# A change to a kernel

A Trainium2 kernel in raw Bass. Each change is traced through the code before it is run; then its result is given, and at the end why.

## The inputs

From the reference program:

~~~python
D_MODEL = 1024
BATCH = 1
SEQ = 512
DEPTH = 2
HEAD_DIM = 64
Q_BLOCK = 128
ROPE_THETA = 10000.0
NORM_EPS = 1e-6
FOX_HEADS = 6
FOX_WIDTH = FOX_HEADS * HEAD_DIM
FORGET_BIAS_LO = 1.0
FORGET_BIAS_HI = 4.0
DIL_HEADS = 6
DIL_WIDTH = DIL_HEADS * HEAD_DIM
DIL_PAIRS = ((128, 1), (512, 4), (2048, 16))
DIL_BLOCK = 128
MLA_HEADS = 4
MLA_Q_RANK = 256
MLA_KV_RANK = 256
MLA_NOPE_DIM = 64
MLA_ROPE_DIM = 32
MLA_V_DIM = 64
MLA_WIDTH = MLA_HEADS * MLA_V_DIM
N_BRANCHES = 3
IN_SIZES = (FOX_WIDTH, FOX_WIDTH, FOX_WIDTH, FOX_HEADS,
            DIL_WIDTH, DIL_WIDTH, DIL_WIDTH,
            MLA_Q_RANK, MLA_KV_RANK, MLA_ROPE_DIM,
            N_BRANCHES * D_MODEL)
IN_WIDTH = sum(IN_SIZES)
D_FF = 2816
N_EXPERTS = 8
TOP_K = 2
D_FF_EXPERT = 1408
N_DENSE = (DEPTH + 1) // 2
N_MOE = DEPTH // 2
PLE_DIM = 256
MAX_POS_OFFSET = 1024
kernel_name = "hybrid_fox_dilated_mla_moe_trunk"
~~~

The reference program's inputs, by name, type and shape:

~~~text
x: float32 [1, 512, 1024]
p: float32 [2, 1, 512, 256]
positions: int32 [1, 512]
mix_norm: float32 [2, 1024]
w_in: float32 [2, 1024, 5926]
b_forget: float32 [2, 6]
mla_q_norm: float32 [2, 256]
mla_kv_norm: float32 [2, 256]
w_uq: float32 [2, 256, 384]
w_ukv: float32 [2, 256, 512]
w_br_fox: float32 [2, 384, 1024]
w_br_dil: float32 [2, 384, 1024]
w_br_mla: float32 [2, 256, 1024]
w_out: float32 [2, 1024, 1024]
ffn_norm: float32 [2, 1024]
w_ffn_gate: float32 [1, 1024, 2816]
w_ffn_up: float32 [1, 1024, 2816]
w_ffn_down: float32 [1, 2816, 1024]
w_router: float32 [1, 1024, 8]
w_exp_gate: float32 [1, 8, 1024, 1408]
w_exp_up: float32 [1, 8, 1024, 1408]
w_exp_down: float32 [1, 8, 1408, 1024]
ple_norm: float32 [2, 1024]
w_ple_gate: float32 [2, 1024, 1024]
w_ple_proj: float32 [2, 256, 1024]
final_norm: float32 [1024]
~~~

## The kernel

This version passes the check below. Parts that the changes do not touch are left out, as marked.

~~~python
from contextlib import ExitStack, contextmanager
import numpy as np
import concourse.bass as bass
from concourse import mybir
F32 = mybir.dt.float32
F32R = mybir.dt.float32r
I32 = mybir.dt.int32
U32 = mybir.dt.uint32
ALU = mybir.AluOpType
ACT = mybir.ActivationFunctionType
P = 128
D = 1024
T = 512
DEPTH = 2
HD = 64
KC = D // P
# ... lines 17 to 22 left out
RANK = 256
# ... lines 24 to 42 left out
C_CKV = C_CQ + RANK
C_KR = C_CKV + RANK
C_GATES = C_KR + ROPE_M
K_IDENT, K_ONES, K_ROTD, K_ROTM = 0, P, 2 * P, 3 * P
K_BIAS = 4 * P
K_FREQ = K_BIAS + 2 * T
K_EPS, K_HALFPI = K_FREQ + 2, K_FREQ + 3
K_IOTA = K_FREQ + 4
K_BEFORE = K_IOTA + EXPERTS
# ... lines 52 to 58 stand in the diff
PI_C = float(np.float32(TWO_PI - PI_A - PI_B))
SIN_MAX = 3.1415925
ROUND_MAGIC = 1.5 * 2.0**23
DIL_PAIRS = ((128, 1), (512, 4), (2048, 16))
def constant_table():
    c = np.zeros((P, K_COLS), np.float32)
    c[:, K_IDENT:K_IDENT + P] = np.eye(P)
    c[:, K_ONES:K_ONES + P] = 1.0
    for base, width, half in ((0, HD, HD // 2), (HD, HD, HD // 2)):
# ... lines 68 to 85 left out
    c[:, K_HALFPI] = np.pi / 2
# ... lines 87 to 90 left out
class Tally:
    def __init__(self, sem, start=CREDIT):
        self.sem, self.base, self.k = sem, start, 0
    def add(self, n=1):
        self.k += n
    def inc(self):
        self.k += 1
        return 1
    def next(self, n=1):
        self.k += n
        return self.base + self.k
    def now(self, back=0):
        return self.base + (self.k - back)
class Tallies:
# ... lines 105 to 110 stand in the diff
        self.negd_landed = Tally(s["negd_landed"], 0)
        self.out_landed = Tally(s["out_landed"], 0)
        self.unit_done = Tally(s["unit_done"])
        self.x_turns = Tally(s["x_turns"])
        self.v_turns = Tally(s["v_turns"])
        self.p_turns = Tally(s["p_turns"])
        self.out_turns = Tally(s["out_turns"])
        self.norm_mm = Tally(s["norm_mm"])
        self.rot_done = Tally(s["rot_done"])
# ... lines 120 to 134 left out
        self.act_step = Tally(s["act_step"])
# ... lines 136 to 150 left out
        self.dve_step = Tally(s["dve_step"])
        self.raw_zeroed = Tally(s["raw_zeroed"])
        self.x_turned = Tally(s["x_turned"])
        self.ang_ready = Tally(s["ang_ready"])
        self.hf_ready = Tally(s["hf_ready"])
        self.hlo_ready = Tally(s["hlo_ready"])
        self.q_ready = Tally(s["q_ready"])
        self.rope_ready = Tally(s["rope_ready"])
# ... lines 159 to 214 left out
def build_trunk(nc, a, out):
    with ExitStack() as ctx:
# ... lines 217 to 228 left out
        const = sb("const", [P, K_COLS])
        gains = sb("gains", [P, 3 * DEPTH + 1, KC])
        gains_r = sb("gains_r", [P, 2 * DEPTH, RANK // P])
        b_forget = sb("b_forget", [FOX_HEADS, DEPTH])
        cos_d, sin_d = sb("cos_d", [P, T]), sb("sin_d", [P, T])
        cos_m, sin_m = sb("cos_m", [P, T]), sb("sin_m", [P, T])
        tmp = sb("tmp", [P, 4, T])
# ... lines 236 to 259 left out
        cq_raw = at("cq_raw", [P, 2, T], F32, at1)
        cn_hi = at("cn_hi", [P, 2, T], F32R, at1 + 4096)
        cn_lo = at("cn_lo", [P, 2, T], F32R, at1 + 8192)
        ckv_raw = at("ckv_raw", [P, 2, T], F32, at1 + 12288)
# ... lines 264 to 285 left out
        trig = at("trig", [P, 4, T], F32, at0 + 2048)
        ident = const[:, K_IDENT:K_IDENT + P]
        ones = const[:, K_ONES:K_ONES + P]
        rot_d = const[:, K_ROTD:K_ROTD + P]
        rot_m = const[0:QK_M, K_ROTM:K_ROTM + QK_M]
        ps = ctx.enter_context(nc.psum_tensor("ps", [P, 8, T], F32))
        def sem(name):
            return ctx.enter_context(nc.semaphore(name))
        w_landed0 = sem("w_landed0")
        w_landed1 = sem("w_landed1")
        e_landed0 = sem("e_landed0")
        e_landed1 = sem("e_landed1")
        e_landed2 = sem("e_landed2")
# ... lines 299 to 304 stand in the diff
        negd_landed = sem("negd_landed")
        out_landed = sem("out_landed")
        unit_done = sem("unit_done")
        x_turns = sem("x_turns")
        v_turns = sem("v_turns")
        p_turns = sem("p_turns")
        out_turns = sem("out_turns")
        norm_mm = sem("norm_mm")
        rot_done = sem("rot_done")
# ... lines 314 to 330 left out
        act_step = sem("act_step")
# ... lines 332 to 346 left out
        dve_step = sem("dve_step")
        raw_zeroed = sem("raw_zeroed")
        x_turned = sem("x_turned")
        ang_ready = sem("ang_ready")
        hf_ready = sem("hf_ready")
        hlo_ready = sem("hlo_ready")
        q_ready = sem("q_ready")
        rope_ready = sem("rope_ready")
# ... lines 355 to 380 left out
        cw_ready = sem("cw_ready")
        y_taken = sem("y_taken")
        y32_ready = sem("y32_ready")
        ylo_ready = sem("ylo_ready")
        moe_step = sem("moe_step")
        expert_act_ready = sem("expert_act_ready")
        tokens_added = sem("tokens_added")
        moe_done = sem("moe_done")
        lo_done = sem("lo_done")
# ... lines 390 to 396 stand in the diff
            rank_done=rank_done, htok_turned=htok_turned, gathered=gathered, sel_turned=sel_turned,
            cw_done=cw_done, y_turned=y_turned, scattered=scattered, hthi_ready=hthi_ready,
            hgeven_ready=hgeven_ready, yhi_ready=yhi_ready, hi_done=hi_done, act_step=act_step,
            sq_ready=sq_ready, root_ready=root_ready, hn_ready=hn_ready, raw_ready=raw_ready,
            k_ready=k_ready, sig_ready=sig_ready, mhi_ready=mhi_ready, ahi_ready=ahi_ready,
            exp_done=exp_done, pt_even=pt_even, ohi_ready=ohi_ready, fz_ready=fz_ready,
            phi_ready=phi_ready, pp_ready=pp_ready, share_ready=share_ready, dve_step=dve_step,
            raw_zeroed=raw_zeroed, x_turned=x_turned, ang_ready=ang_ready, hf_ready=hf_ready,
            hlo_ready=hlo_ready, q_ready=q_ready, rope_ready=rope_ready, v_ready=v_ready,
# ... lines 406 to 417 left out
        def rows(w, chunks):
            return w.rearrange("(c p) n -> p c n", c=chunks)
        block = ctx.enter_context(nc.Block())
        @block.sync
        def _(sp):
            t = Tallies(sems)
            loads = Tally(lo_done)
            landed = [t.w_landed0, t.w_landed1]
            slot = [0]
            def load(src, chunks, width):
                s = slot[0]
                sp.wait_ge(lo_done, loads.now(back=1))
                dst = w_raw[:, s, 0:chunks * width].rearrange("p (c n) -> p c n", c=chunks)
                sp.dma_start(dst, src).then_inc(landed[s].sem, 16)
                loads.add()
                slot[0] = 1 - s
            e_loads = Tally(expert_unit_done, RING)
            e_landed = [t.e_landed0, t.e_landed1, t.e_landed2, t.e_landed3, t.e_landed4, t.e_landed5]
            def load_expert(s, src, chunks, free=1):
                if free:
                    sp.wait_ge(expert_unit_done, e_loads.now(back=RING - free))
                sp.dma_start(ring[s][:, 0:chunks * P].rearrange("p (c n) -> p c n", c=chunks), src).then_inc(e_landed[s].sem, 16)
                e_loads.add()
# ... lines 441 to 447 stand in the diff
                for l in range(DEPTH):
                    for n, name in enumerate(("mix_norm", "ffn_norm", "ple_norm")):
                        sp.dma_start(gains[:, 3 * l + n, :], a[name][l].rearrange("(c p) -> p c", p=P)).then_inc(setup_landed, 16)
                    for n, name in enumerate(("mla_q_norm", "mla_kv_norm")):
                        sp.dma_start(gains_r[:, 2 * l + n, :], a[name][l].rearrange("(c p) -> p c", p=P)).then_inc(setup_landed, 16)
                sp.dma_start(gains[:, 3 * DEPTH, :], a["final_norm"].rearrange("(c p) -> p c", p=P)).then_inc(setup_landed, 16)
                sp.dma_start(b_forget[:], a["b_forget"].rearrange("l h -> h l")).then_inc(setup_landed, 16)
            sp.wait_ge(raw_zeroed, t.raw_zeroed.next())
            for l in range(DEPTH):
                w_in = a["w_in"][l]
                with turns(sp, 3, {loads: 2}) as j:
# ... lines 459 to 463 left out
                with turns(sp, 3, {loads: 2}) as j:
# ... lines 465 to 472 left out
                with turns(sp, KC, {loads: 4}) as m:
# ... lines 474 to 477 left out
                    sp.wait_ge(lo_done, loads.now(back=1))
                    at_chunk = 0
                    for n, src in branches:
                        dst = w_raw[:, s, at_chunk * P:(at_chunk + n) * P].rearrange("p (c n) -> p c n", c=n)
                        sp.dma_start(dst, src).then_inc(landed[s].sem, 16)
# ... lines 483 to 485 left out
                with turns(sp, KC // 2, {loads: 2}) as m:
                    for s in range(2):
                        load(cols(a["w_out"][l], KC, m * 2 * P + s * P), KC, P)
                sp.dma_start(p_tok[:], a["p"][l, 0].rearrange("(b p) d -> p b d", p=P)).then_inc(p_landed, 16)
                def expert(gate_w, up_w, down_w, col0=0):
                    with turns(sp, FB, {loads: 2}) as f:
                        load(cols(gate_w, KC, col0 + f * P), KC, P)
                        load(cols(up_w, KC, col0 + f * P), KC, P)
                    with turns(sp, KC // 2, {loads: 2}) as m:
# ... lines 495 to 505 left out
                if l % 2:
                    sp.wait_ge(tops_ready, t.tops_ready.next())
                    with turns(sp, ROUNDS, {e_loads: EXPERTS * EXPERT_UNITS}) as r:
                        with sp.If(sp.value_load(tops[0:1, bass.ds(r, 1)]) > 0):
                            with turns(sp, EXPERTS, {e_loads: EXPERT_UNITS}) as e:
                                pick = lambda w: w[l // 2, bass.ds(e, 1)].rearrange("o k n -> (o k) n")
                                gate_w, up_w, down_w = pick(a["w_exp_gate"]), pick(a["w_exp_up"]), pick(a["w_exp_down"])
                                with turns(sp, FB // 3, {e_loads: RING}) as f:
# ... lines 514 to 521 left out
                with turns(sp, KC // 2, {loads: 2}) as m:
                    for s in range(2):
                        load(cols(a["w_ple_gate"][l], KC, m * 2 * P + s * P), KC, P)
            for b in range(TB):
                sp.wait_ge(out_ready, t.out_ready.next(2))
                sp.dma_start(out[0, b * P:(b + 1) * P, :], x_tok[:, b, :]).then_inc(out_landed, 16)
            sp.wait_ge(out_landed, 16 * TB)
        @block.gpsimd
        def _(pool):
# ... lines 531 to 543 left out
            def attention(pairs, n_rows):
                pool.wait_ge(q_ready, t.q_ready.now())
                pool.wait_ge(k_ready, t.k_ready.now())
                pool.wait_ge(rope_ready, t.rope_ready.now())
# ... lines 548 to 562 left out
            for l in range(DEPTH):
# ... lines 564 to 575 left out
                t.rope_ready.add(6), t.v_ready.add(3), t.qrow_ready.add()
# ... lines 577 to 581 left out
                t.rope_ready.add(1 + MLA_HEADS), t.v_ready.add(4), t.k_ready.add(4)
# ... lines 583 to 600 left out
        def _(pe):
# ... lines 602 to 604 left out
            pe.nop().then_inc(x_turns, CREDIT)
# ... lines 606 to 624 left out
            def product(dst, s, cols, hi, lo, first=True, last=True):
                n, width = len(cols), dst.shape[0]
                for i, (c, k) in enumerate(cols):
                    wh, wl = w_hi[:, s, c:c + width], w_lo[:, s, c:c + width]
                    nc.tensor.matmul(dst, wh, hi[:, k, :], start=(first and i == 0), stop=False)
                    nc.tensor.matmul(dst, wh, lo[:, k, :], start=False, stop=False)
                    matmul = nc.tensor.matmul(dst, wl, hi[:, k, :], start=False, stop=(last and i == n - 1))
# ... lines 632 to 639 left out
            def first_units(banks, width=P):
                units = [next_unit() for _ in banks]
                for k in range(KC):
                    pe.wait_ge(hlo_ready, t.hlo_ready.next())
                    for bank, unit in zip(banks, units):
                        last = product(ps[:, bank, :], unit, [(k * width, k)], h_hi, h_lo, first=(k == 0), last=(k == KC - 1))
                        if k == KC - 1:
                            last.then_inc(unit_done, t.unit_done.inc())
            def norm_sums(chunks, bank=7):
                for k in range(chunks):
                    pe.wait_ge(sq_ready, t.sq_ready.next())
                    nc.tensor.matmul(ps[:, bank, :], ones, sq[:, k % 2, :], start=(k == 0), stop=(k == chunks - 1)).then_inc(norm_mm, t.norm_mm.inc())
            def turn(dst_bank, src):
                for b in range(TB):
                    last = nc.tensor.transpose(ps[:, dst_bank, b * P:(b + 1) * P], src[:, b * P:(b + 1) * P], ident)
# ... lines 655 to 667 left out
            def attention(pairs, n_rows):
# ... lines 669 to 711 left out
                    t.olo_ready.add()
                pe.wait_ge(rope_ready, t.rope_ready.now())
                pe.wait_ge(q_ready, t.q_ready.now())
                pe.wait_ge(k_ready, t.k_ready.now())
                scores(0, 0)
                with turns(pe, pairs - 1, {t.q_staged: 4, t.v_staged: 4, t.s_taken: 8, t.s_done: 8, t.p_ready: 8, t.pt_even: 4,
                                           t.pt_odd: 4, t.t_done: 8, t.pv_done: 2, t.olo_ready: 1}) as j:
                    pair(j, False)
                pair(pairs - 1, True)
# ... lines 721 to 727 stand in the diff
                for b in range(TB):
                    last = nc.tensor.transpose(ps[:, k % 2, b * P:(b + 1) * P], x_tok[:, b, k * P:(k + 1) * P], ident)
                last.then_inc(x_turns, t.x_turns.inc())
                t.x_turned.add()
            pe.wait_ge(x_turned, t.x_turned.now())
            for l in range(DEPTH):
                norm_sums(KC)
                pe.wait_ge(q_ready, t.q_ready.now())
                pe.wait_ge(k_ready, t.k_ready.now())
# ... lines 737 to 754 left out
                with turns(pe, 3, {t.lo_done: 2, t.unit_done: 2, t.raw_ready: 2, t.rot_done: 2, t.rope_ready: 2}):
# ... lines 756 to 758 left out
                    for s in range(2):
                        pe.wait_ge(raw_ready, t.raw_ready.next())
                        pe.wait_ge(rope_ready, t.rope_ready.now(back=s))
                        nc.tensor.matmul(ps[:, 2 + s, :], rot_d, tmp[:, s, :], start=True, stop=True).then_inc(rot_done, t.rot_done.inc())
                        t.rope_ready.add()
                pe.wait_ge(rope_ready, t.rope_ready.now())
                v_blocks(3)
                pe.wait_ge(v_ready, t.v_ready.now())
                pe.wait_ge(qrow_ready, t.qrow_ready.next())
# ... lines 768 to 777 stand in the diff
                    last = product(ps[0:QK_M, hd, :], s, [(k * MLA_HEADS * QK_M + hd * QK_M, k) for k in range(2)], cn_hi, cn_lo)
                last.then_inc(unit_done, t.unit_done.inc())
                for hd in range(MLA_HEADS):
                    pe.wait_ge(raw_ready, t.raw_ready.next())
# ... lines 782 to 788 stand in the diff
                    last = product(ps[:, hd, :], s, [(k * MLA_HEADS * P + hd * P, k) for k in range(2)], cn_hi, cn_lo)
                last.then_inc(unit_done, t.unit_done.inc())
                pe.wait_ge(rope_ready, t.rope_ready.now())
                for hd in range(MLA_HEADS):
                    pe.wait_ge(raw_ready, t.raw_ready.next())
                    if hd >= 2:
                        pe.wait_ge(v_ready, t.v_ready.now(back=1))
                    turn(4 + hd % 2, tmp[:, hd % 2, :]).then_inc(v_turns, t.v_turns.inc())
                    t.v_ready.add()
# ... lines 798 to 800 left out
                with turns(pe, KC, {t.lo_done: 4, t.unit_done: 4, t.sig_ready: 3, t.mlo_ready: 1}):
# ... lines 802 to 807 left out
                    for b, (c0, c1) in enumerate(((0, 3), (3, 6), (6, 8))):
# ... lines 809 to 821 left out
                norm_sums(KC)
# ... lines 823 to 850 left out
                def turn_h():
                    for bank in range(2 * TB):
                        for k in range(KC // 2):
                            last = nc.tensor.transpose(ps[:, bank, k * P:(k + 1) * P],
                                                       h_hi[:, bank % 2 * (KC // 2) + k, bank // 2 * P:(bank // 2 + 1) * P].bitcast(F32), ident)
                        last.then_inc(htok_turned, t.htok_turned.inc())
                    for bank in range(2 * TB):
                        pe.wait_ge(hthi_ready, t.hthi_ready.next())
                        for k in range(KC // 2):
                            last = nc.tensor.transpose(ps[:, bank, k * P:(k + 1) * P],
                                                       h_lo[:, bank % 2 * (KC // 2) + k, bank // 2 * P:(bank // 2 + 1) * P].bitcast(F32), ident)
                        last.then_inc(htok_turned, t.htok_turned.inc())
                    pe.wait_ge(htlo_ready, t.htlo_ready.next(2 * TB))
                def expert_product(s, chunks, acts):
                    e_landed[s].add(16)
                    pe.wait_ge(e_landed[s].sem, e_landed[s].now())
                    for k in range(chunks):
                        last = nc.tensor.matmul(ps[:, s, 0:CAP], ring[s][:, k * P:(k + 1) * P], acts[:, k, :],
                                                start=(k == 0), stop=(k == chunks - 1))
# ... lines 870 to 880 left out
                def turn_outputs(half):
                    pe.wait_ge(y_taken, t.y_taken.now(back=0 if half else 2))
                    for tile, (j0, _) in enumerate(SLOT_TILES):
# ... lines 884 to 889 left out
                def gathered_expert():
                    pe.wait_ge(sel_ready, t.sel_ready.next())
                    for tile, (j0, _) in enumerate(SLOT_TILES):
# ... lines 893 to 896 left out
                    for pair in range(KC // 2):
                        taken = t.hgodd_ready if pair % 2 else t.hgeven_ready
                        pe.wait_ge(taken.sem, taken.now())
                        for k in (2 * pair, 2 * pair + 1):
                            for i, part in enumerate((h_hi, h_lo)):
# ... lines 902 to 911 left out
                    for tile, (j0, _) in enumerate(SLOT_TILES):
# ... lines 913 to 928 left out
                    for m in range(KC):
# ... lines 930 to 932 left out
                        for tile, (_, r0) in enumerate(SLOT_TILES):
# ... lines 934 to 942 left out
                else:
# ... lines 944 to 953 left out
                    for b in range(TB):
                        for before_b in range(b + 1):
                            lhs = const[:, K_BEFORE:K_BEFORE + P] if before_b == b else ones
# ... lines 957 to 975 left out
                norm_sums(KC)
# ... lines 977 to 995 left out
            norm_sums(KC)
# ... lines 997 to 1005 left out
        def _(act):
            t = Tallies(sems)
            act.nop().then_inc(hi_done, CREDIT)
            act.nop().then_inc(act_step, CREDIT)
# ... lines 1010 to 1027 left out
            act.nop().then_inc(silu_ready, CREDIT)
            act.nop().then_inc(selt_ready, CREDIT)
            landed = [t.w_landed0, t.w_landed1]
            slot = [0]
            A = nc.scalar.activation
            def split_hi(dmas=1):
                s = slot[0]
                landed[s].add(16 * dmas)
                act.wait_ge(landed[s].sem, landed[s].now())
# ... lines 1037 to 1049 stand in the diff
                    A(hi[:, k, :], tmp[:, 2 + k % 2, :], ACT.Copy).then_inc(hn_ready, t.hn_ready.inc())
            def v_blocks(units):
                for j in range(units):
                    split_hi()
                    act.wait_ge(unit_done, t.unit_done.next())
                    act.wait_ge(v_turns, t.v_turns.now(back=min(j, 1)))
                    A(tmp[:, j % 2, :], ps[:, j % 2, :], ACT.Copy).then_inc(raw_ready, t.raw_ready.inc())
                    t.v_turns.add()
            def attention(pairs, pair0):
                def exponentials(s, blocks=range(TB)):
                    if blocks[0] == 0:
                        act.wait_ge(neg_ready, t.neg_ready.next())
                    for qb in blocks:
                        n = (qb + 1) * P
                        A(probs[:, s, qb, 0:n], probs[:, s, qb, 0:n], ACT.Exp, bias=sneg[:, s, qb:qb + 1],
                                 accum_out=ssum[:, s, qb:qb + 1]).then_inc(exp_done, t.exp_done.inc())
                def even_block(kb):
# ... lines 1067 to 1069 left out
                    A(pt[:, o:o + n], ps[:, 4, 0:n], ACT.Copy).then_inc(pt_even, t.pt_even.inc())
# ... lines 1071 to 1073 left out
                def pair(j, last):
# ... lines 1075 to 1079 left out
                    if not last:
                        exponentials(0, (0, 1))
                    even_block(2)
                    if not last:
                        exponentials(0, (2, 3))
                    act.wait_ge(pv_done, t.pv_done.now())
                    A(o_hi[:, pair0 + j, :], ps[:, 6, :], ACT.Copy).then_inc(ohi_ready, t.ohi_ready.inc())
                exponentials(0)
                with turns(act, pairs - 1, {t.neg_ready: 2, t.exp_done: 8, t.t_done: 8, t.pv_done: 2, t.pt_even: 4,
# ... lines 1089 to 1107 stand in the diff
                    split_hi()
                    act.wait_ge(unit_done, t.unit_done.next())
                    A(k_all[0:HD, j * 2, :], ps[0:HD, 1, :], ACT.Copy)
                    A(k_all[0:HD, j * 2 + 1, :], ps[HD:P, 1, :], ACT.Copy).then_inc(k_ready, t.k_ready.inc())
                split_hi()
                t.unit_done.add()
                act.wait_ge(fz_taken, t.fz_taken.next())
                A(scan_t[:, 1, :], scan_t[:, 0, :], ACT.Abs).then_inc(act_step, t.act_step.inc())
                act.wait_ge(act_step, t.act_step.now())
                A(scan_t[:, 2, :], scan_t[:, 1, :], ACT.Exp, scale=-1.0).then_inc(act_step, t.act_step.inc())
                act.wait_ge(act_step, t.act_step.now())
                A(scan_t[:, 3, :], scan_t[:, 2, :], ACT.Ln, bias=1.0).then_inc(fz_ready, t.fz_ready.inc())
                v_blocks(3)
                attention(3, 0)
                with turns(act, 3, {t.hi_done: 2, t.w_landed0: 16, t.w_landed1: 16, t.unit_done: 2, t.raw_ready: 2, t.rope_ready: 2}):
                    for s in range(2):
                        split_hi()
                        act.wait_ge(unit_done, t.unit_done.next())
                        act.wait_ge(rope_ready, t.rope_ready.now(back=s))
                        A(tmp[:, s, :], ps[:, s, :], ACT.Copy, scale=HD**-0.5 if s == 0 else 1.0).then_inc(raw_ready, t.raw_ready.inc())
                    t.rope_ready.add(2)
                act.wait_ge(rope_ready, t.rope_ready.now())
                v_blocks(3)
                attention(3, 3)
                for n in range(5):
                    split_hi()
                    act.wait_ge(unit_done, t.unit_done.next())
                    if n == 4:
                        act.wait_ge(v_turns, t.v_turns.now())
                        A(tmp[0:QK_M, 0, :], ps[0:QK_M, 4, :], ACT.Copy).then_inc(raw_ready, t.raw_ready.inc())
# ... lines 1138 to 1146 stand in the diff
                for hd in range(MLA_HEADS):
# ... lines 1148 to 1154 stand in the diff
                act.wait_ge(rope_ready, t.rope_ready.now())
                for hd in range(MLA_HEADS):
                    A(k_all[0:NOPE, hd, :], ps[0:NOPE, hd, :], ACT.Copy).then_inc(k_ready, t.k_ready.inc())
                    act.wait_ge(v_turns, t.v_turns.now(back=min(hd, 1)))
                    A(tmp[:, hd % 2, :], ps[:, hd, :], ACT.Copy).then_inc(raw_ready, t.raw_ready.inc())
                    t.v_turns.add()
                attention(2, 6)
                with turns(act, KC, {t.hi_done: 4, t.w_landed0: 32, t.w_landed1: 64, t.unit_done: 4, t.sig_ready: 3,
                                     t.m_ready: 1, t.mhi_ready: 1, t.mlo_ready: 1}) as m:
                    for b in range(3):
# ... lines 1165 to 1167 left out
                        A(sg[:, b, :], ps[:, b, :], ACT.Sigmoid).then_inc(sig_ready, t.sig_ready.inc())
# ... lines 1169 to 1171 left out
                    A(m_hi[:, m, :], tmp[:, 0, :], ACT.Copy).then_inc(mhi_ready, t.mhi_ready.inc())
                    t.mlo_ready.add()
                with turns(act, KC // 2, {t.hi_done: 2, t.w_landed0: 16, t.w_landed1: 16, t.unit_done: 2}):
# ... lines 1175 to 1178 left out
                norm(x, KC, 7, D)
                for c in range(PLE // P):
                    act.wait_ge(p_turns, t.p_turns.next())
                    A(p_hi[:, c, :], ps[:, 4 + c, :], ACT.Copy).then_inc(phi_ready, t.phi_ready.inc())
                norm_hi(range(KC), h_hi)
                def expert():
                    with turns(act, FB, {t.hi_done: 2, t.w_landed0: 16, t.w_landed1: 16, t.unit_done: 2, t.af_ready: 1,
# ... lines 1186 to 1189 left out
                        A(sg[:, 0, :], ps[:, 0, :], ACT.Silu).then_inc(sig_ready, t.sig_ready.inc())
# ... lines 1191 to 1193 left out
                        A(a_hi[:, f, :], tmp[:, 0, :], ACT.Copy).then_inc(ahi_ready, t.ahi_ready.inc())
                    with turns(act, KC // 2, {t.hi_done: 2, t.w_landed0: 16, t.w_landed1: 16, t.unit_done: 2}):
# ... lines 1196 to 1198 left out
                def gate_block(n):
                    act.wait_ge(expert_unit_done, t.expert_unit_done.next())
                    A(silu[:, n, :], ps[:, 2 * n, 0:CAP], ACT.Silu).then_inc(silu_ready, t.silu_ready.inc())
                    t.expert_unit_done.add()
                def upper_outputs(half):
                    for tile in range(2):
                        act.wait_ge(y32_ready, t.y32_ready.next())
                        A(y_hi[:, tile, half * T:(half + 1) * T], tmp[:, 2 * half + tile, :], ACT.Copy)\
                            .then_inc(yhi_ready, t.yhi_ready.inc())
                def gathered_expert():
                    for tile in range(2):
                        act.wait_ge(sel_turned, t.sel_turned.next())
                        A(sel_t[:, tile, :], ps[:, 4 + tile, :], ACT.Copy).then_inc(selt_ready, t.selt_ready.inc())
                    for pair in range(0, KC // 2, 2):
                        act.wait_ge(gathered, t.gathered.next())
                        A(hg[:, 2 * pair:2 * pair + 2, :], ps[:, 6, 0:2 * CAP].rearrange("p (k n) -> p k n", k=2), ACT.Copy)\
# ... lines 1215 to 1224 left out
                if l % 2 == 0:
                    with turns(act, 2, {t.hi_done: EXPERT_UNITS, t.w_landed0: 8 * EXPERT_UNITS, t.w_landed1: 8 * EXPERT_UNITS,
# ... lines 1227 to 1229 left out
                else:
# ... lines 1231 to 1233 left out
                    for bank in range(2 * TB):
                        A(h_hi[:, bank, :], ps[:, bank, :], ACT.Copy).then_inc(hthi_ready, t.hthi_ready.inc())
                    act.wait_ge(gap_ready, t.gap_ready.next())
                    A(route[:, 9, :, 0:1], route[:, 8, :, 0:1], ACT.Exp).then_inc(share_ready, t.share_ready.inc())
# ... lines 1238 to 1246 left out
                norm(x, KC, 7, D)
                def embedded(n):
                    A(pp[:, n, :], ps[:, n % 7, :], ACT.Copy).then_inc(pp_ready, t.pp_ready.inc())
                split_hi()
                act.wait_ge(unit_done, t.unit_done.next())
                for k in range(2):
                    norm_hi((k,), h_hi)
                    embedded(k)
                norm_hi((2,), h_hi)
                split_hi()
                act.wait_ge(unit_done, t.unit_done.next())
                for k in range(3, KC):
                    embedded(k - 1)
                    norm_hi((k,), h_hi)
                embedded(KC - 1)
                def gates(split):
                    for s in range(2):
# ... lines 1264 to 1267 left out
                        A(sg[:, s, :], ps[:, 2 + s, :], ACT.Sigmoid).then_inc(sig_ready, t.sig_ready.inc())
                        t.x_upd.add()
                gate_turns = KC // 2 - last_layer
                with turns(act, gate_turns, {t.hi_done: 2, t.w_landed0: 16, t.w_landed1: 16, t.unit_done: 2, t.x_upd: 2, t.sig_ready: 2}):
# ... lines 1272 to 1275 left out
            norm(x, KC, 7, D)
        @block.vector
        def _(dve):
# ... lines 1279 to 1281 left out
            dve.nop().then_inc(x_turned, CREDIT)
            dve.nop().then_inc(ang_ready, CREDIT)
            dve.nop().then_inc(hf_ready, CREDIT)
            dve.nop().then_inc(hlo_ready, CREDIT)
            dve.nop().then_inc(q_ready, CREDIT)
            dve.nop().then_inc(rope_ready, CREDIT)
# ... lines 1288 to 1309 left out
            dve.nop().then_inc(htlo_ready, CREDIT)
            dve.nop().then_inc(sel_ready, CREDIT)
            dve.nop().then_inc(hgodd_ready, CREDIT)
            dve.nop().then_inc(expert_act_ready, CREDIT)
            dve.nop().then_inc(tokens_added, CREDIT)
            dve.nop().then_inc(moe_done, CREDIT)
            dve.nop().then_inc(cw_ready, CREDIT)
            dve.nop().then_inc(y_taken, CREDIT)
            dve.nop().then_inc(y32_ready, CREDIT)
# ... lines 1319 to 1328 stand in the diff
                for k in range(chunks):
                    dve.wait_ge(hlo_ready, t.hlo_ready.now())
                    V.scalar_tensor_tensor(out=tmp[:, 2 + k % 2, :], in0=src[:, k, :], scalar=gain[:, k:k + 1],
                                                  in1=rstd[:], op0=ALU.mult, op1=ALU.mult).then_inc(hf_ready, t.hf_ready.inc())
                    if k:
                        dve.wait_ge(hf_ready, t.hf_ready.now(back=1))
                        lower(k - 1)
                dve.wait_ge(hf_ready, t.hf_ready.now())
                lower(chunks - 1)
            def rope(s, bank, n_rows, cos_t, sin_t, outs):
                dve.wait_ge(raw_ready, t.raw_ready.next())
                dve.wait_ge(rope_ready, t.rope_ready.now())
                V.tensor_tensor(tmp[0:n_rows, 2, :], tmp[0:n_rows, s, :], cos_t[0:n_rows, :], ALU.mult)
                dve.wait_ge(rot_done, t.rot_done.next())
                V.tensor_tensor(tmp[0:n_rows, 3, :], ps[0:n_rows, bank, :], sin_t[0:n_rows, :], ALU.mult).then_inc(dve_step, t.dve_step.inc())
                dve.wait_ge(dve_step, t.dve_step.now())
                for dst, r0, r1 in outs:
                    last = V.tensor_tensor(dst, tmp[r0:r1, 2, :], tmp[r0:r1, 3, :], ALU.add)
                last.then_inc(rope_ready, t.rope_ready.inc())
# ... lines 1348 to 1353 left out
            def attention(pairs, pair0, kind):
                def maxima(s):
                    for qb in range(TB):
# ... lines 1357 to 1359 left out
                        V.tensor_tensor_reduce(out=probs[:, s, qb, 0:n], in0=ps[:, qb, 0:n],
                                                      in1=const[:, K_BIAS + kind * T + T - n:K_BIAS + (kind + 1) * T],
                                                      scale=1.0, scalar=-3e38, op0=ALU.add, op1=ALU.max,
# ... lines 1363 to 1395 left out
            def routing():
# ... lines 1397 to 1401 left out
                iota = const[:, K_IOTA:K_IOTA + EXPERTS]
                for n, src, index, hot in ((1, 0, 3, 4), (2, 5, 6, 7)):
                    for b in range(TB):
                        last = V.max(out=r(n, b), in_=r(src, b))
                    last.then_inc(dve_step, t.dve_step.inc())
                    dve.wait_ge(dve_step, t.dve_step.now())
                    for b in range(TB):
                        last = V.max_index(out=route_i[:, b, :], in_max=r(n, b), in_values=r(src, b))
# ... lines 1410 to 1439 left out
                for bank in range(2 * TB):
                    V.tensor_copy(h_lo[:, bank, :], ps[:, bank, :]).then_inc(htlo_ready, t.htlo_ready.inc())
                dve.wait_ge(rank_done, t.rank_done.next())
                dve.wait_ge(mask_ready, t.mask_ready.now())
                V.scalar_tensor_tensor(out=route[:, 6], in0=ps[:, 5, 0:TB * EXPERTS].rearrange("p (b e) -> p b e", b=TB), scalar=1.0,
                                       in1=route[:, 3], op0=ALU.add, op1=ALU.mult).then_inc(dve_step, t.dve_step.inc())
                dve.wait_ge(dve_step, t.dve_step.now())
                V.tensor_scalar(rank_tab[:, :, 0:EXPERTS], route[:, 6], 1.0, None, ALU.subtract)
                V.reduce_max(gate[0:1, 3:4], ps[0:1, 5, TB * EXPERTS:(TB + 1) * EXPERTS], mybir.AxisListType.X)\
                    .then_inc(dve_step, t.dve_step.inc())
                dve.wait_ge(dve_step, t.dve_step.now())
                for r in range(ROUNDS):
                    last = V.tensor_scalar(tops[:, r:r + 1], gate[0:1, 3:4], float(r * CAP), None, ALU.subtract)
# ... lines 1453 to 1458 stand in the diff
            for n in range(2):
                ang, turns_n = trig[:, n, :], tmp[:, 0, :]
                V.tensor_scalar(ang, trig[:, 3, :], const[:, K_FREQ + n:K_FREQ + n + 1], None, ALU.mult).then_inc(dve_step, t.dve_step.inc())
                dve.wait_ge(dve_step, t.dve_step.now())
                V.tensor_scalar(turns_n, ang, 1.0 / TWO_PI, ROUND_MAGIC, ALU.mult, ALU.add).then_inc(dve_step, t.dve_step.inc())
                dve.wait_ge(dve_step, t.dve_step.now())
                V.tensor_scalar(turns_n, turns_n, ROUND_MAGIC, None, ALU.subtract).then_inc(dve_step, t.dve_step.inc())
                dve.wait_ge(dve_step, t.dve_step.now())
                for part in (PI_A, PI_B, PI_C):
# ... lines 1468 to 1479 stand in the diff
                with turns(dve, 3, {t.unit_done: 2, t.q_ready: 1}) as j:
                    dve.wait_ge(unit_done, t.unit_done.next())
                    V.tensor_scalar(q_all[0:HD, j * 2, :], ps[0:HD, 0, :], HD**-0.5, None, ALU.mult)
                    V.tensor_scalar(q_all[0:HD, j * 2 + 1, :], ps[HD:P, 0, :], HD**-0.5, None, ALU.mult).then_inc(q_ready, t.q_ready.inc())
                    t.unit_done.add()
                dve.wait_ge(unit_done, t.unit_done.next())
                V.tensor_scalar(scan_t[:, 0, :], ps[0:FOX_HEADS, 5, :], b_forget[:, l:l + 1], None, ALU.add).then_inc(fz_taken, t.fz_taken.inc())
                dve.wait_ge(fz_taken, t.fz_taken.now())
                V.tensor_scalar(scan[:, 1, :], scan_t[:, 0, :], 0.0, None, ALU.min).then_inc(dve_step, t.dve_step.inc())
# ... lines 1489 to 1493 left out
                while d < T:
                    src, dst = scan[:, at_row, :], scan[:, 1 - at_row, :]
                    V.tensor_copy(dst[:, 0:d], src[:, 0:d]).then_inc(dve_step, t.dve_step.inc())
                    dve.wait_ge(dve_step, t.dve_step.now())
                    add = V.tensor_tensor(dst[:, d:T], src[:, d:T], src[:, 0:T - d], ALU.add)
                    d, at_row = 2 * d, 1 - at_row
                    if d < T:
                        add.then_inc(dve_step, t.dve_step.inc())
                        dve.wait_ge(dve_step, t.dve_step.now())
                    else:
                        add.then_inc(negd_ready, t.negd_ready.inc())
# ... lines 1505 to 1510 stand in the diff
                        t.unit_done.add()
                        rope(s, 2 + s, P, cos_d, sin_d, [(dst[0:HD, j * 2, :], 0, HD), (dst[0:HD, j * 2 + 1, :], HD, P)])
# ... lines 1513 to 1524 stand in the diff
                    dve.wait_ge(v_turns, t.v_turns.next())
                    V.tensor_copy(v_all[:, :, hd * HD:(hd + 1) * HD],
                                         ps[:, 4 + hd % 2, :].rearrange("p (b n) -> p b n", b=TB)[:, :, NOPE:P]).then_inc(v_ready, t.v_ready.inc())
                attention(2, 6, 0)
                with turns(dve, KC, {t.unit_done: 4, t.sig_ready: 3, t.dve_step: 2, t.m_ready: 1, t.mhi_ready: 1, t.mlo_ready: 1}) as m:
                    dve.wait_ge(unit_done, t.unit_done.next(4))
                    dve.wait_ge(sig_ready, t.sig_ready.next(3))
                    for b in range(3):
                        last = V.tensor_tensor(tmp[:, b, :], sg[:, b, :], ps[:, 3 + b, :], ALU.mult)
# ... lines 1534 to 1546 left out
                norm(x, KC, gains[:, 3 * l + 1, :], h_hi, h_lo)
# ... lines 1548 to 1563 left out
                def select(e):
# ... lines 1565 to 1567 left out
                    for b in range(TB):
                        last = V.tensor_scalar(sel[:, b, :], const[:, K_SLOTS:K_SLOTS + CAP], rank_e[:, b, :], None, ALU.is_equal)
# ... lines 1570 to 1643 left out
                norm(x, KC, gains[:, 3 * l + 2, :], h_hi, h_lo)
# ... lines 1645 to 1656 left out
            for k in range(KC):
                V.scalar_tensor_tensor(out=x[:, k, :], in0=x[:, k, :], scalar=gains[:, 3 * DEPTH, k:k + 1],
# ... lines 1659 to 1666 left out
def kernel(**inputs):
# ... lines 1668 to 1673 left out
    tables = {"const": constant_table()}
    for name in _INS + ["const"]:
# ... lines 1676 to 1682 left out
~~~

## The check

Each version is built for the chip and then run in the instruction-level simulator with its race detector on. The run must end, and the outputs must be finite and agree with the reference within bounds. A version can fail by a data race, a semaphore race, a deadlock, NaN or inf, wrong values, a read of memory that it has not written, or a refusal by the build. The simulator fills memory that was never written with NaN and refuses most reads of bytes that still belong to an earlier tile.

## Change 1, to the kernel above

~~~diff
--- before.py
+++ after.py
@@ -52,7 +52,7 @@
 K_SLOTS = K_BEFORE + P
 K_COLS = K_SLOTS + CAP
 EXPERT_UNITS = 2 * FB + KC
-SETUP_LANDED = 16 * (2 + 5 * DEPTH + 2)
+SETUP_LANDED = 16 * (1 + 5 * DEPTH + 2)
 TWO_PI = 2 * np.pi
 PI_A = 6.28125
 PI_B = float(np.float32(np.round((TWO_PI - PI_A) * 2**21) / 2**21))
@@ -105,6 +105,7 @@
     def __init__(self, s):
         self.w_landed0 = Tally(s["w_landed0"], 0)
         self.w_landed1 = Tally(s["w_landed1"], 0)
+        self.table_landed = Tally(s["table_landed"], 0)
         self.setup_landed = Tally(s["setup_landed"], 0)
         self.x_landed = Tally(s["x_landed"], 0)
         self.p_landed = Tally(s["p_landed"], 0)
@@ -299,6 +300,7 @@
         e_landed3 = sem("e_landed3")
         e_landed4 = sem("e_landed4")
         e_landed5 = sem("e_landed5")
+        table_landed = sem("table_landed")
         setup_landed = sem("setup_landed")
         x_landed = sem("x_landed")
         p_landed = sem("p_landed")
@@ -390,7 +392,7 @@
         q_staged = sem("q_staged")
         v_staged = sem("v_staged")
         sems = dict(
-            w_landed0=w_landed0, w_landed1=w_landed1, setup_landed=setup_landed, x_landed=x_landed,
+            w_landed0=w_landed0, w_landed1=w_landed1, setup_landed=setup_landed, table_landed=table_landed, x_landed=x_landed,
             p_landed=p_landed, negd_landed=negd_landed, out_landed=out_landed, unit_done=unit_done,
             x_turns=x_turns, v_turns=v_turns, p_turns=p_turns, out_turns=out_turns, norm_mm=norm_mm,
             rot_done=rot_done, s_done=s_done, t_done=t_done, pv_done=pv_done, route_done=route_done,
@@ -441,7 +443,7 @@
             def cols(w, chunks, c0, width=P):
                 start = c0 if isinstance(c0, int) else sp.snap(c0)
                 return rows(w, chunks)[:, :, bass.ds(start, width)]
-            sp.dma_start(const[:], a["const"]).then_inc(setup_landed, 16)
+            sp.dma_start(const[:], a["const"]).then_inc(table_landed, 16)
             sp.dma_start(x_tok[:], a["x"][0].rearrange("(b p) d -> p b d", p=P)).then_inc(x_landed, 16)
             sp.dma_start(pos_i[:], a["positions"].to_broadcast([P, T])).then_inc(setup_landed, 16)
             with nc.allow_non_contiguous_dma(reason="small gain vectors"):
@@ -721,7 +723,7 @@
                 pe.wait_ge(s_taken, t.s_taken.now())
                 pe.wait_ge(olo_ready, t.olo_ready.now())
             pe.wait_ge(x_landed, 16)
-            pe.wait_ge(setup_landed, SETUP_LANDED)
+            pe.wait_ge(table_landed, 16)
             for k in range(KC):
                 if k >= 2:
                     pe.wait_ge(x_turned, t.x_turned.now(back=1))
@@ -768,10 +770,12 @@
                 attention(3, HD + 1)
                 for n in range(5):
                     product(ps[:, n, :], next_unit(), block_cols(KC), h_hi, h_lo).then_inc(unit_done, t.unit_done.inc())
+                    if n == 2:
+                        norm_sums(2)
                 pe.wait_ge(raw_ready, t.raw_ready.next())
                 nc.tensor.matmul(ps[0:QK_M, 5, :], rot_m, tmp[0:QK_M, 0, :], start=True, stop=True).then_inc(rot_done, t.rot_done.inc())
                 t.rope_ready.add()
-                norm_sums(2)
+                norm_sums(2, 6)
                 pe.wait_ge(hlo_ready, t.hlo_ready.next(2))
                 s = next_unit()
                 for hd in range(MLA_HEADS):
@@ -782,7 +786,6 @@
                     pe.wait_ge(rope_ready, t.rope_ready.now(back=min(hd, 1)))
                     nc.tensor.matmul(ps[0:QK_M, 5 + hd % 2, :], rot_m, tmp[0:QK_M, hd % 2, :], start=True, stop=True).then_inc(rot_done, t.rot_done.inc())
                     t.rope_ready.add()
-                norm_sums(2)
                 pe.wait_ge(hlo_ready, t.hlo_ready.next(2))
                 s = next_unit()
                 for hd in range(MLA_HEADS):
@@ -1037,13 +1040,17 @@
                 act.wait_ge(unit_done, t.hi_done.now(back=1))
                 A(w_hi[:, s, :], w_raw[:, s, :], ACT.Copy).then_inc(hi_done, t.hi_done.inc())
                 slot[0] = 1 - s
-            def norm(src, chunks, bank, dim):
+            def squares(src, chunks):
                 for k in range(chunks):
                     act.wait_ge(norm_mm, t.norm_mm.now(back=1))
                     A(sq[:, k % 2, :], src[:, k, :], ACT.Square).then_inc(sq_ready, t.sq_ready.inc())
                     t.norm_mm.add()
+            def root(bank, dim):
                 act.wait_ge(norm_mm, t.norm_mm.now())
                 A(rstd[:], ps[:, bank, :], ACT.Sqrt, bias=const[:, K_EPS:K_EPS + 1], scale=1.0 / dim).then_inc(root_ready, t.root_ready.inc())
+            def norm(src, chunks, bank, dim):
+                squares(src, chunks)
+                root(bank, dim)
             def norm_hi(blocks, hi):
                 for k in blocks:
                     act.wait_ge(hf_ready, t.hf_ready.next())
@@ -1089,19 +1096,21 @@
                                             t.ohi_ready: 1}) as j:
                     pair(j, False)
                 pair(pairs - 1, True)
-            for n, (cos_t, sin_t) in enumerate(((cos_d, sin_d), (cos_m, sin_m))):
-                act.wait_ge(ang_ready, t.ang_ready.next())
-                A(sin_t[:], trig[:, n, :], ACT.Sin)
-                A(trig[:, 2 + n, :], trig[:, n, :], ACT.Abs).then_inc(act_step, t.act_step.inc())
-                act.wait_ge(act_step, t.act_step.now())
-                A(cos_t[:], trig[:, 2 + n, :], ACT.Sin, scale=-1.0, bias=const[:, K_HALFPI:K_HALFPI + 1]).then_inc(act_step, t.act_step.inc())
-            act.wait_ge(x_turned, t.x_turned.next(KC))
+            act.wait_ge(table_landed, 16)
             for _ in range(2):
                 split_hi()
+            act.wait_ge(x_turned, t.x_turned.next(KC))
             for l in range(DEPTH):
                 last_layer = l == DEPTH - 1
                 norm(x, KC, 7, D)
                 norm_hi(range(KC), h_hi)
+                if l == 0:
+                    for n, (cos_t, sin_t) in enumerate(((cos_d, sin_d), (cos_m, sin_m))):
+                        act.wait_ge(ang_ready, t.ang_ready.next())
+                        A(sin_t[:], trig[:, n, :], ACT.Sin)
+                        A(trig[:, 2 + n, :], trig[:, n, :], ACT.Abs).then_inc(act_step, t.act_step.inc())
+                        act.wait_ge(act_step, t.act_step.now())
+                        A(cos_t[:], trig[:, 2 + n, :], ACT.Sin, scale=-1.0, bias=const[:, K_HALFPI:K_HALFPI + 1]).then_inc(act_step, t.act_step.inc())
                 with turns(act, 3, {t.hi_done: 2, t.w_landed0: 16, t.w_landed1: 16, t.unit_done: 2, t.k_ready: 1}) as j:
                     split_hi()
                     t.unit_done.add()
@@ -1138,9 +1147,13 @@
                     else:
                         dst = cq_raw if n < 2 else ckv_raw
                         A(dst[:, n % 2, :], ps[:, n, :], ACT.Copy).then_inc(act_step, t.act_step.inc())
-                act.wait_ge(act_step, t.act_step.now())
-                norm(cq_raw, 2, 7, RANK)
-                norm_hi(range(2), cn_hi)
+                    if n in (1, 3):
+                        act.wait_ge(act_step, t.act_step.now())
+                        squares(dst, 2)
+                    if n == 2:
+                        root(7, RANK)
+                        norm_hi(range(2), cn_hi)
+                root(6, RANK)
                 split_hi()
                 act.wait_ge(unit_done, t.unit_done.next())
                 t.rope_ready.add()
@@ -1148,7 +1161,6 @@
                     act.wait_ge(rope_ready, t.rope_ready.now(back=min(hd, 1)))
                     A(tmp[0:QK_M, hd % 2, :], ps[0:QK_M, hd, :], ACT.Copy, scale=QK_M**-0.5).then_inc(raw_ready, t.raw_ready.inc())
                     t.rope_ready.add()
-                norm(ckv_raw, 2, 7, RANK)
                 norm_hi(range(2), cn_hi)
                 split_hi()
                 act.wait_ge(unit_done, t.unit_done.next())
@@ -1319,10 +1331,13 @@
             dve.nop().then_inc(ylo_ready, CREDIT)
             dve.nop().then_inc(moe_step, CREDIT)
             V = nc.vector
-            def norm(src, chunks, gain, hi, lo):
+            def inverse_root():
                 dve.wait_ge(root_ready, t.root_ready.next())
                 V.reciprocal(rstd[:], rstd[:]).then_inc(dve_step, t.dve_step.inc())
                 dve.wait_ge(dve_step, t.dve_step.now())
+            def norm(src, chunks, gain, hi, lo, inverted=False):
+                if not inverted:
+                    inverse_root()
                 def lower(k):
                     dve.wait_ge(hn_ready, t.hn_ready.next())
                     V.tensor_tensor(lo[:, k, :], tmp[:, 2 + k % 2, :], hi[:, k, :].bitcast(F32), ALU.subtract).then_inc(hlo_ready, t.hlo_ready.inc())
@@ -1453,6 +1468,10 @@
                 last.then_inc(tops_ready, t.tops_ready.inc())
                 dve.wait_ge(tops_ready, t.tops_ready.now())
             V.memset(w_raw[:], 0.0).then_inc(raw_zeroed, t.raw_zeroed.inc())
+            for k in range(KC):
+                dve.wait_ge(x_turns, t.x_turns.next())
+                V.tensor_copy(x[:, k, :], ps[:, k % 2, :]).then_inc(x_turned, t.x_turned.inc())
+            dve.wait_ge(table_landed, 16)
             dve.wait_ge(setup_landed, SETUP_LANDED)
             V.tensor_copy(trig[:, 3, :], pos_i[:]).then_inc(dve_step, t.dve_step.inc())
             dve.wait_ge(dve_step, t.dve_step.now())
@@ -1468,12 +1487,7 @@
                     V.scalar_tensor_tensor(out=ang, in0=turns_n, scalar=-part, in1=ang, op0=ALU.mult, op1=ALU.add).then_inc(dve_step, t.dve_step.inc())
                     dve.wait_ge(dve_step, t.dve_step.now())
                 V.tensor_scalar(ang, ang, SIN_MAX, -SIN_MAX, ALU.min, ALU.max).then_inc(ang_ready, t.ang_ready.inc())
-            for k in range(KC):
-                dve.wait_ge(x_turns, t.x_turns.next())
-                V.tensor_copy(x[:, k, :], ps[:, k % 2, :]).then_inc(x_turned, t.x_turned.inc())
             dve.wait_ge(x_turned, t.x_turned.now())
-            dve.wait_ge(act_step, t.act_step.now() + 4)
-            t.act_step.add(4)
             for l in range(DEPTH):
                 norm(x, KC, gains[:, 3 * l, :], h_hi, h_lo)
                 V.memset(q_all[HD:HD + 1, :, :], 1.0).then_inc(qrow_ready, t.qrow_ready.inc())
@@ -1505,6 +1519,9 @@
                 assert at_row == 1
                 v_blocks(3)
                 attention(3, 0, 0)
+                if l == 0:
+                    dve.wait_ge(act_step, t.act_step.now() + 4)
+                    t.act_step.add(4)
                 V.memset(k_all[HD:HD + 1, :, :], 0.0).then_inc(qrow_ready, t.qrow_ready.inc())
                 with turns(dve, 3, {t.unit_done: 2, t.raw_ready: 2, t.rot_done: 2, t.dve_step: 2, t.rope_ready: 2}) as j:
                     for s, dst in enumerate((q_all, k_all)):
@@ -1513,12 +1530,14 @@
                 v_blocks(3)
                 attention(3, 3, 1)
                 t.unit_done.add(5)
+                norm(cq_raw, 2, gains_r[:, 2 * l, :], cn_hi, cn_lo)
+                dve.wait_ge(hlo_ready, t.hlo_ready.now())
                 rope(0, 5, QK_M, cos_m, sin_m, [(k_all[NOPE:QK_M, hd, :], NOPE, QK_M) for hd in range(MLA_HEADS)])
-                norm(cq_raw, 2, gains_r[:, 2 * l, :], cn_hi, cn_lo)
+                inverse_root()
                 t.unit_done.add()
                 for hd in range(MLA_HEADS):
                     rope(hd % 2, 5 + hd % 2, QK_M, cos_m, sin_m, [(q_all[0:QK_M, hd, :], 0, QK_M)])
-                norm(ckv_raw, 2, gains_r[:, 2 * l + 1, :], cn_hi, cn_lo)
+                norm(ckv_raw, 2, gains_r[:, 2 * l + 1, :], cn_hi, cn_lo, inverted=True)
                 t.unit_done.add()
                 for hd in range(MLA_HEADS):
                     t.raw_ready.add()
~~~

### Trace

1. The hunks, in order.
- `SETUP_LANDED` falls to `16 * (1 + 5 * DEPTH + 2)`; a new semaphore `table_landed` counts the `const` DMA.
- PE waits on `table_landed` instead of `setup_landed`.
- PE sums: `norm_sums(2)` into bank 7 after unit 2, `norm_sums(2, 6)` into bank 6 after the K rotation, and the third call removed.
- ACT: `norm` splits into `squares` and `root`; the sin/cos block moves after layer 0's `norm_hi`; `split_hi` moves before the `x_turned` wait; the MLA squares and roots are interleaved with the five units.
- DVE: `inverse_root` leaves `norm`, with an `inverted` flag; the x copies go before the angles; the `act_step` wait of 4 moves after `attention(3, 0, 0)`; the MLA norms and ropes are reordered over `tmp`, `rstd`, `cn_lo` and `cq_raw`.

2. Setup counts. The DMAs left on `setup_landed` are `pos_i`, 5 × 2 gains, the final norm and `b_forget`: 13, so 208. The constant is 16 × (1 + 10 + 2) = 208. Each semaphore is awaited only at its full value, which the Trainium skill on DMA says is the point where all data has landed.

PE reads `ident`, `ones` and the rotation tables after `table_landed`. ACT reads `K_EPS` and `K_HALFPI` after `act.wait_ge(table_landed, 16)`. DVE awaits both semaphores before using `K_FREQ` and the gains. The Pool's early lines are left out.

3. Start-up order. Could it deadlock? DVE takes x turns 0 to 7 after PE's transposes; PE needs `x_landed`, the table and `x_turned` back by one. DVE then computes the angles and enters `norm`. ACT does its two splits, awaits x, squares, takes the root, runs `norm_hi`, and only then awaits `ang_ready`, which DVE issued before its norm. There is no cycle.

The angles use `tmp[:, 0, :]`, while the norm uses rows 2 and 3. The full list of buffers aliasing `trig` is left out, so nothing is charged there.

4. The sin/cos wait. ACT adds 4 to `act_step` in the trig block and later 2 in the scan. DVE waits for base + 4 after the first attention; one FIFO engine supplies the increments, and the first four are the trig ones. `cos_d` is first read in `rope` after this wait. It closes.

5. MLA on PE and ACT. At n = 1 ACT waits on its copies and squares `cq_raw` into `sq` 0 and 1; the `norm_mm` waits need only earlier sums. At n = 2 it splits, awaits unit 2, copies `ckv_raw` row 0, and calls `root(7, RANK)`. PE has finished product 2 and runs `norm_sums(2)` into bank 7, so root is released.

DVE inverts, writes `tmp` row 2 and then row 3, and ACT's `norm_hi` consumes them. At n = 3 ACT squares `ckv_raw`, with each square behind a `norm_mm` wait. PE sums these after products 3 and 4 and the rotation; `root(6, RANK)` follows n = 4. No cycle shows here.

6. Does `root(6)` overwrite `rstd` while DVE still reads it? ACT's `norm_hi` awaited both `hf_ready` increments, which come from the two instructions reading `rstd`. Closed.

Bank 6: PE's next write is the q rotation for hd = 1, after the `raw_ready` of hd = 1, an ACT instruction behind `root(6)` on its FIFO queue. Closed. Bank 7 is next written later in the layer, long after `root(7)`.

7. `cn_hi` and `cn_lo`. PE awaits two `hlo_ready` before the q product. The second normalisation's `norm_hi` is behind ACT's q copies, which await that product; DVE's `lower` awaits `hn_ready`. So neither overwrites the operands early.

8. `tmp` rows 2 and 3 on DVE, first join: cq norm, then K rope. `lower(1)` reads `tmp[:, 3, :]`, and rope writes rows 2 and 3. The added `dve.wait_ge(hlo_ready, t.hlo_ready.now())` covers both `lower` reads. Closed, and it shows that a read followed by an overwrite on DVE itself is given a completion wait.

9. Second join: four q ropes, then `norm(ckv_raw, ..., inverted=True)`. For hd = 3 the rope ends with
`last = V.tensor_tensor(dst, tmp[r0:r1, 2, :], tmp[r0:r1, 3, :], ALU.add)` and `last.then_inc(rope_ready, ...)`, reading rows 2 and 3 on partitions 0 to QK_M − 1.

Which wait comes next on DVE? `t.unit_done.add()` is bookkeeping in Python. `inverse_root()` is skipped. Then at k = 0 comes `dve.wait_ge(hlo_ready, t.hlo_ready.now())`. That count still stands at the cq norm's second increment, already awaited before the K rope, so it passes at once. Then `V.scalar_tensor_tensor(out=tmp[:, 2 + k % 2, :], ...)` overwrites row 2. At k = 1 the same stale `hlo_ready` value passes and row 3 is overwritten; the first `hf_ready` wait comes after that.

10. Does anything else order them? Before the change, `norm` began with the reciprocal and a wait on its `dve_step` increment; that instruction stands behind the rope's add on the DVE queue, so the wait covered the add. The new `inverse_root()` stands before the four ropes, so its wait covers nothing of hd = 3. ACT's `hn_ready` matters only in `lower`, after the write. `raw_ready`, `rot_done` and `dve_step` inside rope 3 are awaited before the add, not after it.

11. Could DVE's queue alone be enough? The Trainium skill on VectorE says the per-op drain is not a data-visibility fence and that an instruction which is not held may start earlier. Rope 0 to rope 3 guard exactly this pair with `dve.wait_ge(rope_ready, t.rope_ready.now())` before writing row 2, and the norm's loop guards row reuse with its `hlo_ready` wait, at k = 2 against `lower(0)`. Those guards serve same-engine overwrites, and here the matching one is gone. The add and the overwrite are left unordered, in both layers.

12. Ranking. Counts, banks, `rstd` and the deadlock questions close. The open place is the reuse of `tmp` rows 2 and 3 between the last q rope and the second latent norm. It is present in the program on every schedule, and a detector that follows semaphore order should report it before any value could differ. The forecast is a data race; the remaining doubt is whether the detector accepts DVE queue order for a write after a read.

Verdict before the run: it fails with a data race (chance of passing: 27 in 100).

### Result

The version failed with a data race.

~~~text
RaceCondition: Single-core race (core 0)
WRITE(tmp) without proper synchronization with prior op READ(tmp) which is DVE instruction #370, but this WRITE is only synchronized with DVE instructions through #369.
Prior Instruction I-8198 : DVE TensorTensor wait:S[dve_step]>=62 out=[dt.float32@q_all_53_set+1536:[[3072, 96], [1, 512]]] in=[dt.float32@tmp_set+1024:[[2048, 96], [1, 512]], dt.float32@tmp_set+1536:[[2048, 96], [1, 512]]] op=AluOpType.add  update:S[rope_ready]++1
Current Instruction I-8200 : DVE TensorScalarPtr wait:S[hlo_ready]>=14 out=[dt.float32@tmp_set+1024:[[2048, 128], [1, 512]]] in=[dt.float32@ckv_raw_62_set:[[1024, 128], [1, 512]], dt.float32@gains_r_set+2:[[8, 128], [1, 1]], dt.float32@rstd_set:[[512, 128], [1, 512]]] op0=AluOpType.mult reverse0=False op1=AluOpType.mult reverse1=False apply_transpose=False is_tensor_scalar_addr=False is_scalar_tensor_tensor=True is_tensor_tensor_scan=False negate_second_output=False  update:S[hf_ready]++1
~~~

## Trying a fix

Step 9 found this fault. The prior DVE TensorTensor, #370, is the hd = 3 rope add updating `rope_ready`; the current write of `tmp` row 2 waits only on the stale `hlo_ready` >= 14, which covers DVE through #369. A completed-`rope_ready` wait before the inverted norm is needed.

~~~diff
--- before.py
+++ after.py
@@ -1538,4 +1538,5 @@
                 for hd in range(MLA_HEADS):
                     rope(hd % 2, 5 + hd % 2, QK_M, cos_m, sin_m, [(q_all[0:QK_M, hd, :], 0, QK_M)])
+                dve.wait_ge(rope_ready, t.rope_ready.now())
                 norm(ckv_raw, 2, gains_r[:, 2 * l + 1, :], cn_hi, cn_lo, inverted=True)
                 t.unit_done.add()
~~~

DVE's own tally has counted the fourth q rope, so `t.rope_ready.now()` names exactly the add that reads rows 2 and 3. Waiting there orders both overwrites after it, in both layers. The increment belongs to an instruction already issued on the same queue, so no cycle arises and no count shifts. The cq norm and K rope already have their waits. The remaining risk is a later fault, in left-out aliases or layer 1, that this race hid. Chance of passing: 86 in 100.

The patched version passed the check.

The run confirms that waiting on the last q rope's `rope_ready` increment removes the race and that no later fault shows in the check; the patched version was not run on a chip. The try is wrong on one point: the cover through #369 does not come from `hlo_ready` >= 14, a count reached before the K rope. It comes from the wait for `dve_step` >= 62, printed on the prior instruction, which covers the multiply in front of the add. The patch cures the fault. It gives up only the possible overlap of that add with the first multiply of the `ckv_raw` norm, and keeps the early `inverse_root()`. The printed code shows no other place to mend.

## Why change 1 failed

The deciding rule, taken from the message, is that DVE queue order is not enough for a write after a read. In the passing kernel, `norm` began with the reciprocal, which stood behind the last rope's add, and a wait on its `dve_step` increment covered that add.

Chip harm is unsettled (not run): the VectorE page says unheld instructions may start earlier, and the stale values it reports are those of a read after a write, while the pair here is a write after a read.

The trace in hindsight. The forecast was right. Steps 9 and 10 decided it, and both hold.

Recounted: 1 + 10 + 2 = 13 setup DMAs, 13 × 16 = 208; two trig rounds of two `act_step` increments give 4; layer 0 issues 8 + 2 = 10 `hlo_ready` increments before the second latent norm, which matches the printed 14 if `CREDIT` is 4 (its value is left out).

The first result settles the doubt in step 12: the checker does not accept DVE queue order for a write after a read. Step 3 left the `trig` aliasing open, because those lines are left out; the patched version passed with that layout unchanged.

To carry over. When a norm's opening instruction and its completion wait are moved earlier, check which scratch reads on the same engine that wait also covered, and whether the next wait met asks for a count that was already reached before those reads.
